# A change to a kernel

A Trainium2 kernel in Tile. Each change is traced through the code before it is run; then its result is given, and at the end why.

## The inputs

From the reference program:

~~~python
D_MODEL = 1024
BATCH = 1
SEQ = 1024
DEPTH = 1
D_MIX = 2 * D_MODEL
D_A = D_MIX // 2
D_B = D_MIX - D_A
A_GROUPS = 8
A_GROUP_DIM = D_A // A_GROUPS
A_CHUNK = 128
B_HEADS = 4
B_DK = D_B // 2 // B_HEADS
B_DV = D_B // B_HEADS
B_GATE_RANK = 16
B_GATE_TAU = 16.0
B_CHUNK = 64
D_IN = 3 * D_A + 2 * B_HEADS * B_DK + 2 * D_B + B_GATE_RANK
EPS = 1e-6
_first_inputs = first_inputs
_narrow_inputs = first_inputs
D_PLE = 256
M_HEADS = 4
M_HEAD_DIM = 128
M_WIDTH = M_HEADS * M_HEAD_DIM
M_CONV = 5
M_CHUNK = 64
N_GATE = 4 * M_HEADS
A_HEADS = 8
A_KV_HEADS = 2
A_HEAD_DIM = 64
A_WIDTH = A_HEADS * A_HEAD_DIM
A_KV_WIDTH = A_KV_HEADS * A_HEAD_DIM
A_GROUP = A_HEADS // A_KV_HEADS
WINDOW = 128
A_BLOCK = 128
MIX_WIDTH = M_WIDTH + A_WIDTH
IN_WIDTH = 4 * M_WIDTH + N_GATE + A_WIDTH + 2 * A_KV_WIDTH
D_FF = ((-(-8 * D_MODEL // 3) + 255) // 256) * 256
ALPHA = (2 * DEPTH) ** 0.25
BETA = (8 * DEPTH) ** -0.25
LN_EPS = 1e-5
MH_EPS = 1e-6
_first_inputs_2 = second_inputs
def setup_inputs(seed=0):
    out = dict(first_inputs(seed))
    for name, value in second_inputs(seed + 1).items():
        if name != "x":
            out[name + "_2"] = value
    for name, value in third_inputs(seed + 2).items():
        if name != "x":
            out[name + "_3"] = value
    return out
def setup_inputs(seed=0):
    import zlib
    import numpy as np
    out = dict(_drawn_inputs(seed))
    spreads = {}
    factors = {}
    for name, (base, spread) in spreads.items():
        noise = np.random.default_rng([zlib.crc32(name.encode()), seed]).standard_normal(out[name].shape)
        drawn = base * np.exp(spread * noise) if base else spread * noise
        out[name] = __import__('jax').numpy.asarray(drawn.astype(out[name].dtype))
    for name, factor in factors.items():
        out[name] = (out[name] * factor).astype(out[name].dtype)
    return out
~~~

## The kernel

This version passes the check below. Parts that the changes do not touch are left out, as marked.

~~~python
import math
from contextlib import ExitStack
import numpy as np
import concourse.bass as bass
import concourse.tile as tile
from concourse import mybir
from concourse.masks import make_identity
F32 = mybir.dt.float32
F32R = mybir.dt.float32r
U32 = mybir.dt.uint32
AF = mybir.ActivationFunctionType
ALU = mybir.AluOpType
AX = mybir.AxisListType
PSUM = bass.MemoryType.PSUM
DRAM = bass.MemoryType.DRAM
S = 1024
D = 1024
P = 128
NT = S // P
KT = D // P
KP = 2
NW = 6
PASS = 0.64
class Core:
    def __init__(self, ctx, tc):
        self.tc = tc
        self.nc = nc = tc.nc
        self.const = ctx.enter_context(tc.tile_pool(reuse_waits="tile", name="const", bufs=1))
        self.wpool = ctx.enter_context(tc.tile_pool(reuse_waits="tile", name="wpool", bufs=NW))
        self.rawpool = ctx.enter_context(tc.tile_pool(reuse_waits="tile", name="rawpool", bufs=2))
        self.tpool = ctx.enter_context(tc.tile_pool(reuse_waits="tile", name="tpool", bufs=4))
        self.ps_mm = ctx.enter_context(tc.tile_pool(name="ps_mm", bufs=2, space=PSUM))
        self.ps_tr = ctx.enter_context(tc.tile_pool(name="ps_tr", bufs=2, space=PSUM))
        self.ps_mx = ctx.enter_context(tc.tile_pool(name="ps_mx", bufs=3, space=PSUM))
        self.ps_pv = ctx.enter_context(tc.tile_pool(name="ps_pv", bufs=1, space=PSUM))
        self.dram = ctx.enter_context(tc.tile_pool(name="scratch", bufs=1, space=DRAM))
        self.idn = self.const.tile([P, P], F32, name="idn", tag="idn")
        make_identity(nc, self.idn)
        self.expo = self.const.tile([P, 64], F32, name="expo", tag="expo")
        nc.vector.memset(self.expo, -0.5)
        self.small = ctx.enter_context(tc.tile_pool(reuse_waits="tile", name="small", bufs=4))
    def rsqrt(self, ap, n, parts=P):
        self.nc.gpsimd.tensor_tensor(ap, ap, self.expo[:parts, :n], op=ALU.pow)
    def piece(self, src, n=512, kp=KP, scale=None, scale2=1.0):
        nc = self.nc
        w = self.wpool.tile([P, 2, kp, n], F32R, name="w", tag="w")
        raw = self.rawpool.tile([P, kp, n], F32, name="wraw", tag="wraw")
        nc.sync.dma_start(raw, src)
        if scale is None:
            nc.scalar.copy(w[:, 1], raw)
            nc.vector.tensor_sub(w[:, 0], raw, w[:, 1].bitcast(F32))
        else:
            for k in range(kp):
                nc.scalar.activation(w[:, 1, k], raw[:, k], AF.Copy, scale=scale[:, k:k + 1])
                nc.vector.scalar_tensor_tensor(
                    w[:, 0, k], raw[:, k], scale[:, k:k + 1], w[:, 1, k].bitcast(F32),
                    op0=ALU.mult, op1=ALU.subtract)
        return w
    def slab(self, src, k0=0, k1=KT, c0=0, n=512, kp=KP, scale=None):
        out = []
        for k in range(k0, k1, kp):
            w = self.piece(src[:, k:k + kp, c0:c0 + n], n, kp,
                           None if scale is None else scale[:, k - k0:k - k0 + kp])
            for j in range(kp):
                out.append((w[:, 1, j], w[:, 0, j]))
        return out
    def new_T(self, kt=KT):
        hi, lo = [], []
        for h in range(2):
            hi.append(self.tpool.tile([P, kt, 512], F32R, name="Thi", tag="T"))
            lo.append(self.tpool.tile([P, kt, 512], F32R, name="Tlo", tag="T"))
        return hi, lo
    def put_T(self, T, m, src, k0=0, kt=KT):
        nc = self.nc
        hi, lo = T[0][m // 4], T[1][m // 4]
        cs = slice((m % 4) * P, (m % 4) * P + P)
        for j in range(0, kt, 4):
            nk = min(4, kt - j)
# ... lines 79 to 98 stand in the diff
    def fm_steps(self, T, W, half, ps, c0, n, k0=0, every=3):
        nc = self.nc
        hi, lo = T[0][half], T[1][half]
        K = len(W)
        for k in range(K):
            wh, wl = W[k][0][:, c0:c0 + n], W[k][1][:, c0:c0 + n]
            nc.tensor.matmul(ps, wh, hi[:, k0 + k], start=k == 0, stop=False)
            nc.tensor.matmul(ps, wh, lo[:, k0 + k], start=False, stop=False)
            nc.tensor.matmul(ps, wl, hi[:, k0 + k], start=False, stop=k == K - 1)
            if k % every == every - 1 and k < K - 1:
                yield PASS * every, 0.0
    def fm(self, *a, **k):
        run(self.fm_steps(*a, **k))
    def mm_ps(self, parts=P, n=512):
        t = self.ps_mm.tile([P, 512], F32, name="mm", tag="mm")
        return t[:parts, :n]
    def mx_ps(self):
        return self.ps_mx.tile([P, 512], F32, name="mx", tag="mx")
    def bc_row(self, pool, src, n=D, tag=None, bufs=None):
        t = pool.tile([P, n], F32, name="bc", tag=tag, **({} if bufs is None else {"bufs": bufs}))
        self.nc.sync.dma_start(t, src.to_broadcast([P, n]))
        return t
    def ln_stats(self, src, n, st, scale=1.0, eps=1e-6):
# ... lines 122 to 124 left out
        for j in range(nb):
            nc.vector.bn_stats(bn[:, j], src[:, j * (n // nb):(j + 1) * (n // nb)])
        nc.vector.bn_aggr(st, bn)
        nc.vector.tensor_scalar(st[:, 1:2], st[:, 1:2], eps, scale, op0=ALU.add, op1=ALU.mult)
        self.rsqrt(st[:, 1:2], 1)
def run(gen):
    for _ in gen:
        pass
def chain(*gens):
    for g in gens:
        yield from g
def after(ready, gen):
    while not ready():
        yield 0.0, 2.0
    yield from gen
class Stream:
    def __init__(self, gen, total):
        self.gen, self.total, self.spent, self.ready, self.over = gen, total, 0.0, 0.0, False
    def step(self, t):
        r = next(self.gen, StopIteration)
        if r is StopIteration:
            self.over = True
            return t
        self.spent += r[0]
        self.ready = t + r[0] + r[1]
        return t + r[0]
def weave(*streams, back=()):
    goal = {id(s): (0.0, s.total) for s in streams}
    goal.update({id(s): (s.spent, max(share, 0.1)) for s, share in back})
    for s in [*streams, *(s for s, _ in back)]:
        s.ready = 0.0
    t = 0.0
    while any(not s.over for s in streams):
        live = [s for s in [*streams, *(s for s, _ in back)] if not s.over]
        ready = [s for s in live if s.ready <= t] or [min(live, key=lambda s: s.ready)]
        s = min(ready, key=lambda s: (s.spent - goal[id(s)][0]) / goal[id(s)][1])
        t = s.step(max(t, s.ready))
def block1(c, i, x1_out):
    nc, tc = c.nc, c.tc
    EPS = 1e-6
    cols, rows = i["cols"], i["rows"]
    with ExitStack() as ctx:
        pc = ctx.enter_context(tc.tile_pool(reuse_waits="tile", name="b1c", bufs=1))
        stage = ctx.enter_context(tc.tile_pool(reuse_waits="tile", name="b1s", bufs=2))
        a_scr = c.dram.tile([NT, P, D], F32, name="a_scr", tag="a_scr")
        b_scr = c.dram.tile([NT, P, D], F32, name="b_scr", tag="b_scr")
        sctx = ExitStack()
        ps_ = sctx.enter_context(tc.tile_pool(reuse_waits="tile", name="b1p", bufs=2))
        preb = c.bc_row(ps_, rows["pre"], tag="pre", bufs=1)
        T = c.new_T()
        for m in range(NT):
            xt = ps_.tile([P, D], F32, name="xt", tag="xt")
            nc.sync.dma_start(xt, i["x"][m])
            jk = ps_.tile([P, D], F32, name="xs", tag="xs")
            ss = c.small.tile([P, 1], F32, name="ss", tag="ss")
            nc.scalar.activation(jk, xt, AF.Square, accum_out=ss)
            nc.vector.tensor_scalar(ss, ss, 1.0 / D, EPS, op0=ALU.mult, op1=ALU.add)
# ... lines 182 to 195 left out
        W = c.slab(i["w_lr"], n=16, kp=8)
        for half in range(2):
# ... lines 198 to 200 left out
        with ExitStack() as actx:
            pa = actx.enter_context(tc.tile_pool(reuse_waits="tile", name="b1a", bufs=1))
# ... lines 203 to 207 left out
                pt = c.ps_tr.tile([P, 4, P], F32, name="pt", tag="tr")
# ... lines 209 to 214 left out
            for j in range(2):
                W = c.slab(i["w_av"][j])
# ... lines 217 to 225 left out
            for j in range(2):
                W = c.slab(i["w_au"][j])
# ... lines 228 to 242 left out
            for j in range(2):
                W = c.slab(i["w_ag"][j])
# ... lines 245 to 253 left out
        with ExitStack() as gctx:
            pg = gctx.enter_context(tc.tile_pool(reuse_waits="tile", name="b1g", bufs=2))
# ... lines 256 to 295 left out
            def project(h, e1, e2, al):
                W = c.slab(i["w_qkv"][h])
# ... lines 298 to 317 left out
            def attend(h, qe, ke, qa, v, al):
                nonlocal nsc
                o = pg.tile([P, NT, 256], F32, name="o", tag="o", bufs=1)
                ss = pg.tile([P, NT], F32, name="oss", tag="oss")
# ... lines 322 to 329 left out
                    kt = c.ps_tr.tile([P, 4, P], F32, name="pt", tag="tr")
# ... lines 331 to 362 left out
            def gate_out(h, o, ss):
                W = c.slab(i["w_bg"][h], n=256, kp=4)
# ... lines 365 to 380 left out
        with ExitStack() as octx:
            po_ = octx.enter_context(tc.tile_pool(reuse_waits="tile", name="b1o", bufs=1))
            acc = [po_.tile([P, D], F32, name=f"acc{m}", tag=f"acc{m}") for m in range(NT)]
            postb = c.bc_row(po_, rows["post"], tag="postb")
            for part, scr in enumerate((a_scr, b_scr)):
                T = c.new_T()
                for m in range(NT):
                    xt = po_.tile([P, D], F32, name="xt", tag="xt", bufs=2)
                    nc.sync.dma_start(xt, scr[m])
                    c.put_T(T, m, xt)
                for j in range(2):
                    W = c.slab(i["w_out"][j], k0=8 * part, k1=8 * part + 8, scale=bng if part else None)
# ... lines 393 to 401 left out
            for m in range(NT):
                xt = po_.tile([P, D], F32, name="xt", tag="xt", bufs=2)
                nc.sync.dma_start(xt, i["x"][m])
                jk = po_.tile([P, D], F32, name="xs", tag="xs", bufs=2)
                ss = c.small.tile([P, 1], F32, name="ss", tag="ss")
# ... lines 407 to 414 left out
ALPHA = 2.0 ** 0.25
# ... lines 416 to 423 left out
def mlstm(c, i, T, mix_scr):
    nc, tc = c.nc, c.tc
    cols = i["cols"]
    with ExitStack() as ctx:
        pc = ctx.enter_context(tc.tile_pool(reuse_waits="tile", name="m_c", bufs=1))
# ... lines 429 to 449 left out
        with ExitStack() as rctx:
            pr = rctx.enter_context(tc.tile_pool(reuse_waits="tile", name="m_r", bufs=1))
            W = c.slab(i["w2_gates"], n=P, kp=8)
# ... lines 453 to 508 left out
                pt = c.ps_tr.tile([P, NT, 36], F32, name="pt", tag="tr")
# ... lines 510 to 512 left out
        pg = ctx.enter_context(tc.tile_pool(reuse_waits="tile", name="m_g", bufs=1))
# ... lines 514 to 519 left out
        def project(h):
            W = c.slab(i["w2_head"][h])
# ... lines 522 to 545 left out
        def mix(h, q, k, v1, to):
# ... lines 547 to 590 left out
            C = None
            for n in range(NT):
# ... lines 593 to 597 left out
                pt = c.ps_tr.tile([P, 4, P], F32, name="pt", tag="tr")
# ... lines 599 to 602 left out
                C = step(0, n, C, w[0][:, n], kf)
            C = None
            for n in range(NT - 1, -1, -1):
                C = step(1, n, C, w[1][:, n], kb[:, n])
# ... lines 607 to 624 left out
def window_attention(c, i, T, mix_scr, qkv):
    nc, tc = c.nc, c.tc
    q, k, v = qkv
    with ExitStack() as ctx:
        pa = ctx.enter_context(tc.tile_pool(reuse_waits="tile", name="w_a", bufs=2))
# ... lines 630 to 644 left out
        for n in range(NT):
            b0, b1 = max(n - 1, 0), min(n + 2, NT)
            nk = (b1 - b0) * P
# ... lines 648 to 652 left out
            for h in range(8):
                lo = 64 * (h // 4)
# ... lines 655 to 662 left out
                pt = c.ps_tr.tile([P, 4, P], F32, name="pt", tag="tr")
# ... lines 664 to 678 left out
def block2(c, i, T, x1_scr, x3_scr):
    nc, tc = c.nc, c.tc
    cols, rows = i["cols"], i["rows"]
    mix_scr = c.dram.tile([NT, P, D], F32, name="mix_scr", tag="mix_scr")
    with ExitStack() as ctx:
        pq = ctx.enter_context(tc.tile_pool(reuse_waits="tile", name="w_q", bufs=1))
# ... lines 685 to 687 left out
        W = c.slab(i["w2_akv"], n=256, kp=4)
        for half in range(2):
# ... lines 690 to 696 left out
        W = c.slab(i["w2_aq"])
        q = [pq.tile([P, S], F32, name=f"aq{f}") for f in range(4)]
        for half in range(2):
# ... lines 700 to 704 left out
    with ExitStack() as ctx:
        po = ctx.enter_context(tc.tile_pool(reuse_waits="tile", name="b2o", bufs=1))
        acc = [po.tile([P, D], F32, name=f"acc{m}", tag=f"acc{m}") for m in range(NT)]
        T3 = c.new_T()
        T4 = c.new_T()
        with ExitStack() as wctx:
            stage = wctx.enter_context(tc.tile_pool(reuse_waits="tile", name="b2s", bufs=2))
            mng = stage.tile([P, 4], F32, name="mng", bufs=1)
            nc.sync.dma_start(mng, cols["mlstm_norm_g_2"])
            g1 = c.bc_row(stage, rows["ln1_g_2"], tag="g1", bufs=1)
            b1 = c.bc_row(stage, rows["ln1_b_2"], tag="b1", bufs=1)
            for m in range(NT):
                xt = stage.tile([P, D], F32, name="xt", tag="xt")
# ... lines 718 to 720 left out
            for j in range(2):
                W = c.slab(i["w2_out"][j], k0=0, k1=4, scale=mng) + c.slab(i["w2_out"][j], k0=4, k1=8)
                for m in range(NT):
                    ps = c.mm_ps()
                    c.tm(T3, W, m, ps, 0, 512)
                    a = acc[m][:, j * 512:(j + 1) * 512]
                    nc.vector.scalar_tensor_tensor(a, a, ALPHA, ps, op0=ALU.mult, op1=ALU.add)
            for m in range(NT):
                st = c.small.tile([P, 2], F32, name="st", tag="st")
                c.ln_stats(acc[m], D, st, eps=1e-5)
                ln_apply(c, acc[m], st, g1, b1)
                c.put_T(T4, m, acc[m])
        with ExitStack() as fctx:
            pf = fctx.enter_context(tc.tile_pool(reuse_waits="tile", name="b2f", bufs=2))
            def up(g):
                W = c.slab(i["w2_ffn_in"][g])
                hid = ([], [])
                for half in range(2):
                    hh = pf.tile([P, 2, 512], F32R, name="hh", tag=f"hh{half}")
                    hl = pf.tile([P, 2, 512], F32R, name="hl", tag=f"hl{half}")
                    for f in range(2):
                        pg = c.mm_ps()
# ... lines 743 to 745 left out
                        pu = c.mm_ps()
                        c.fm(T4, W, half, pu, 256 + f * P, P)
                        nc.vector.tensor_mul(sg, sg, pu)
                        nc.scalar.copy(hh[:, f], sg)
# ... lines 750 to 753 left out
            def down(g, hid):
                W = [c.slab(i["w2_ffn_out"][j], k0=2 * g, k1=2 * g + 2) for j in range(2)]
                for m in range(NT):
                    for j in range(2):
                        ps = c.mm_ps()
                        c.tm(hid, W[j], m, ps, 0, 512)
                        a = acc[m][:, j * 512:(j + 1) * 512]
                        if g == 0:
                            nc.vector.scalar_tensor_tensor(a, a, ALPHA, ps, op0=ALU.mult, op1=ALU.add)
# ... lines 763 to 769 left out
        with ExitStack() as lctx:
            pl = lctx.enter_context(tc.tile_pool(reuse_waits="tile", name="b2l", bufs=1))
            ph, plo = [], []
            for half in range(2):
# ... lines 774 to 777 left out
                nc.scalar.copy(h_, raw)
# ... lines 779 to 782 left out
            rb = {r: c.bc_row(pl, rows[r], tag=r) for r in ("ln2_g_2", "ln2_b_2", "ln_in_g_3", "ln_in_b_3")}
            for j in range(2):
                W = c.slab(i["w2_ple_gate"][j])
                Wp = c.slab(i["w2_ple_proj"][j], k0=0, k1=2)
                for m in range(NT):
                    ps = c.mm_ps()
                    c.tm(T4, W, m, ps, 0, 512)
                    tg = pl.tile([P, 512], F32, name="tg", tag="tg", bufs=2)
                    nc.scalar.activation(tg, ps, AF.Tanh, scale=0.5)
                    ps = c.mm_ps()
                    c.tm(PT, Wp, m, ps, 0, 512)
                    nc.vector.scalar_tensor_tensor(tg, tg, 1.0, ps, op0=ALU.add, op1=ALU.mult)
                    a = acc[m][:, j * 512:(j + 1) * 512]
                    nc.vector.scalar_tensor_tensor(a, tg, 0.5, a, op0=ALU.mult, op1=ALU.add)
            T5 = c.new_T()
            for m in range(NT):
                for g, b in (("ln2_g_2", "ln2_b_2"), ("ln_in_g_3", "ln_in_b_3")):
                    st = c.small.tile([P, 2], F32, name="st", tag="st")
                    c.ln_stats(acc[m], D, st, eps=1e-5)
                    ln_apply(c, acc[m], st, rb[g], rb[b])
                nc.sync.dma_start(x3_scr[m], acc[m])
                c.put_T(T5, m, acc[m])
# ... lines 805 to 810 stand in the diff
    names = ("gc", "ngc", "b", "nb", "be", "kd", "eg")
    out = {n: pc.tile([P, NT, 8], F32, name="c_" + n, tag="c_" + n) for n in names}
    R = 36
    with ExitStack() as ctx:
        pr = ctx.enter_context(tc.tile_pool(reuse_waits="tile", name="g_r", bufs=1))
        alog = pr.tile([P, 1], F32, name="alog")
        nc.sync.dma_start(alog, cols["a_log_3"])
        dtb = pr.tile([P, 1], F32, name="dtb")
        nc.sync.dma_start(dtb, cols["dt_bias_3"])
        nc.scalar.activation(alog, alog, AF.Exp)
        nc.vector.tensor_scalar_mul(alog, alog, -1.0)
        W = c.slab(i["w3_ab"], n=P, kp=8)
# ... lines 823 to 828 left out
        for half in range(2):
            ps = c.mm_ps()
# ... lines 831 to 838 left out
        nc.scalar.activation(t1, t1, AF.Exp, scale=-1.0)
        nc.scalar.activation(t1, t1, AF.Ln, bias=1.0)
        nc.vector.scalar_tensor_tensor(ga, ga, 0.0, t1, op0=ALU.max, op1=ALU.add)
# ... lines 842 to 845 left out
        nc.vector.tensor_tensor_scan(gc, rs, ga, 0.0, op0=ALU.mult, op1=ALU.add)
        nc.scalar.activation(gb, gb, AF.Tanh, scale=0.5)
        nc.vector.tensor_scalar(gb, gb, 1.0, 0.5, op0=ALU.add, op1=ALU.mult)
        gv = gc.rearrange("p (n c) -> p n c", c=64)
        nc.vector.tensor_sub(t1.rearrange("p (n c) -> p n c", c=64), gv[:, :, 63:64].to_broadcast([R, 16, 64]), gv)
# ... lines 851 to 862 left out
        nc.sync.dma_start(gl, l_scr.rearrange("a b -> (a b)")[None, :].to_broadcast([P, 8 * 16]))
        nc.sync.dma_start(g_scr[0:4], gc[0:4])
        for src, dst in ((gc, "gc"), (gb, "b"), (be, "be"), (rs, "eg"), (t1, "kd")):
            tt = pr.tile([R, S], F32, name="tt", tag="tt", bufs=2)
            nc.vector.tensor_copy(tt[0:32], src[0:32])
            nc.vector.tensor_copy(tt[32:36][:, ::-1], src[32:36])
            if dst == "gc":
                nc.sync.dma_start(g_scr[4:8], tt[32:36])
            pt = c.ps_tr.tile([P, NT, 36], F32, name="pt", tag="tr")
            for n in range(NT):
                nc.tensor.transpose(pt[:, n], tt[:, n * P:(n + 1) * P], c.idn[:R, :R])
            for d in range(2):
                ds_, ps_ = slice(4 * d, 4 * d + 4), slice(32 * d, 32 * d + 4)
                nc.vector.tensor_copy(out[dst][:, :, ds_], pt[:, :, ps_])
                if dst in ("gc", "b"):
                    nc.vector.tensor_scalar_mul(out["n" + dst][:, :, ds_], pt[:, :, ps_], -1.0)
    return out
class Gdn:
    def __init__(self, c, i, T, pc):
# ... lines 882 to 887 stand in the diff
        self.g_scr = c.dram.tile([8, S], F32, name="g_scr", tag="g_scr")
        self.l_scr = c.dram.tile([8, 16], F32, name="l_scr", tag="l_scr")
        self.rq = pc.tile([P, 4, NT], F32, name="rq")
        self.convw = pc.tile([P, 5, 12], F32, name="convw3")
        nc.sync.dma_start(self.convw, i["cols"]["conv_w_3"])
        self.ones = pc.tile([P, 1], F32, name="ones")
        nc.vector.memset(self.ones, 1.0)
        self.gl = pc.tile([P, 8, 16], F32, name="gl")
        self.cols = gdn_gates(c, i, T, pc, self.g_scr, self.l_scr, self.gl)
    def zslab(self, stage):
        c, nc = self.c, self.c.nc
        W = c.slab(self.i["w3_z"])
        for m in range(NT):
            ps = c.mm_ps()
            yield from c.tm_steps(self.T, W, m, ps, 0, 512)
            z = stage.tile([P, 512], F32, name="z", tag="nGr")
            nc.scalar.activation(z, ps, AF.Silu)
            nc.sync.dma_start(self.z_scr[m], z)
            yield 2 * PASS, 0.0
    def masks(self, pool):
# ... lines 908 to 918 left out
        for d in range(2):
            for h in range(4):
                nc.sync.dma_start(self.rec_d[d, h][:, :, 0:P].rearrange("m p n -> p m n"),
                                  zero[:, None, :].to_broadcast([P, NT, P]))
    def stage1(self, h, pool, raws):
        c, nc, T = self.c, self.c.nc, self.T
        W = c.slab(self.i["w3_qkv"][h], n=384)
        fmt = []
        for j in range(3):
            raw = raws[(3 * h + j) % len(raws)]
            for half in range(2):
                ps = c.mm_ps()
                yield from c.fm_steps(T, W, half, ps, j * P, P)
                nc.scalar.copy(raw[:, 2 + half * 512:514 + half * 512], ps)
                yield 2 * PASS, 0.0
            cv = pool.tile([P, S], F32, name="cv", tag=f"cv{j}")
            f = j * 4 + h
            nc.scalar.activation(cv, raw[:, 0:S], AF.Copy, scale=self.convw[:, 0, f:f + 1])
            for t in range(1, 5):
                nc.vector.scalar_tensor_tensor(cv, raw[:, t:t + S], self.convw[:, t, f:f + 1], cv,
                                               op0=ALU.mult, op1=ALU.add)
            nc.scalar.activation(cv, cv, AF.Silu)
            fmt.append(cv)
        self.projected.add(h)
# ... lines 943 to 946 left out
        pn = c.mx_ps()
        for j, t in enumerate((q, k)):
            for half in range(2):
                sq = pool.tile([P, 512], F32, name="sq", tag="z")
                nc.scalar.activation(sq, t[:, half * 512:half * 512 + 512], AF.Square)
                for m in range(4):
                    x = j * NT + half * 4 + m
                    nc.tensor.matmul(pn[:, x:x + 1], sq[:, m * P:(m + 1) * P], self.ones, start=True, stop=True)
        nc.vector.tensor_scalar_add(rr.rearrange("p a b -> p (a b)"), pn[:, :2 * NT], 1e-6)
        c.rsqrt(rr.rearrange("p a b -> p (a b)"), 2 * NT)
        nc.vector.tensor_scalar_mul(self.rq[:, h], rr[:, 0], P ** -0.5)
        cl = self.cols
        yield 0.3, 6.0
        def decays(m):
            gr = pool.tile([P, 2, 2 * P], F32, name="gr", tag="gr")
            ts = slice(m * P, (m + 2) * P)
            nc.sync.dma_start(gr, self.g_scr.rearrange("(d h) n -> h d n", d=2)[h, None, :, ts].to_broadcast([P, 2, 2 * P]))
            gm = pool.tile([P, 3, 2, P], F32, name="gm", tag="gm", bufs=2)
            gv = gr.rearrange("p d (x n) -> p d x n", n=P)
            for x in range(2):
                nc.gpsimd.tensor_add(gm[:, 0:2, x], gv[:, 0, None, x].to_broadcast([P, 2, P]), self.mAQ)
            nc.gpsimd.tensor_add(gm[:, 2], gv[:, 1], self.mB[:, None, :].to_broadcast([P, 2, P]))
# ... lines 969 to 975 left out
            pv = c.ps_tr.tile([P, 4, P], F32, name="pt", tag="tr")
# ... lines 977 to 981 left out
            pt = c.ps_tr.tile([P, 4, P], F32, name="pt", tag="tr")
# ... lines 983 to 988 left out
            pt = c.ps_tr.tile([P, 4, P], F32, name="pt", tag="tr")
# ... lines 990 to 1012 left out
    def invert(self, b, pool):
        c, nc = self.c, self.c.nc
        X = pool.tile([P, 32, 32], F32, name="iX", tag="iX")
        pr = pool.tile([P, 16 * 31], F32, name="ip", tag="ip")
        where = [(d, hh, k, ((d * 2 + hh) * 4 + k) * 8) for d in range(2) for hh in range(2) for k in range(4)]
        for d, hh, k, p0 in where:
            nc.sync.dma_start(X[p0:p0 + 8], self.rec_d[d, 2 * b + hh][:, 32 * k:32 * k + 32,
                                                                     P + 32 * k:P + 32 * k + 32])
        nc.gpsimd.affine_select(X, X, pattern=[[1, 32], [-1, 32]], compare_op=ALU.is_gt, fill=0.0, base=0,
                                channel_multiplier=0)
        nc.gpsimd.memset(X.rearrange("p a b -> p (a b)")[:, 0:1024:33], 1.0)
        for r in range(1, 32):
            row = pool.tile([P, 32], F32, name="irow", tag="irow", bufs=2)
            nc.vector.tensor_copy(row[:, 0:r], X[:, r, 0:r])
            for c0 in range(0, r, 16):
                n = min(16, r - c0)
                v = pr[:, :n * (r - c0)].rearrange("p (a b) -> p a b", a=n)
                nc.vector.tensor_mul(v, X[:, c0:r, c0:c0 + n].rearrange("p j c -> p c j"),
                                     row[:, None, c0:r].to_broadcast([P, n, r - c0]))
                nc.vector.tensor_reduce(X[:, r, c0:c0 + n], v, axis=AX.X, op=ALU.add)
            if r % 4 == 0:
                yield 0.0, 5.0
        for d, hh, k, p0 in where:
            nc.sync.dma_start(self.rec_d[d, 2 * b + hh][:, 32 * k:32 * k + 32, 32 * k:32 * k + 32], X[p0:p0 + 8])
        yield 0.0, 0.0
# ... lines 1038 to 1044 left out
    def scan(self, h, d, pool, O, seen, done):
# ... lines 1046 to 1058 left out
        def prep(m, rs_, xl):
# ... lines 1060 to 1064 left out
            yield 0.0
            pP = c.ps_tr.tile([P, 512], F32, name="pt", tag="tr")[:, :64]
            nc.tensor.matmul(pP, L, halves(XT, 32), start=True, stop=True)
            Pm = self.Pz[d, h % 2]
            for b in (slice(0, P),) if d else (slice(0, 32), slice(64, 96)):
                nc.scalar.copy(halves(Pm, 32)[b], pP[b].rearrange("p (a b) -> p a b", b=32))
            kd = L
            (nc.scalar.mul if d else nc.gpsimd.tensor_scalar_mul)(kd, k, cl["kd"][:, m, r:r + 1])
            nc.scalar.activation(k, k, AF.Copy, scale=cl["be"][:, m, r:r + 1])
            yield 0.11
            pZ = c.ps_tr.tile([P, 512], F32, name="pt", tag="tr")[:, :64]
# ... lines 1076 to 1082 left out
            yield 0.11
            pt = c.ps_tr.tile([P, 512], F32, name="pt", tag="tr")
            nc.tensor.matmul(pt[:, 0:P], F, v, start=True, stop=True)
            nc.tensor.matmul(pt[:, P:2 * P], k, F, start=True, stop=True)
            if d == 0:
                nc.scalar.copy(v, pt[:, 0:P])
            else:
                nc.scalar.activation(v, pt[:, 0:P], AF.Copy, scale=cl["b"][:, m, r:r + 1])
            nc.vector.tensor_copy(rs_[:, 0:384].rearrange("p (a b) -> p a b", b=192)[:, :, 0:64],
                                  pt[:, P:2 * P].rearrange("p (a b) -> p a b", b=64))
            yield 0.43
        nxt = load(0)
        O = O(h)
        yield 0.0, 3.0
        for cost in prep(*nxt):
            yield cost, 1.0
        for n in range(NT):
# ... lines 1100 to 1105 left out
            for x in range(2):
# ... lines 1107 to 1109 left out
                if St is None:
                    nc.gpsimd.memset(o, 0.0)
                else:
# ... lines 1113 to 1115 left out
                    nc.vector.scalar_tensor_tensor(u[me], ps[me, 0:P], s, u[me], op0=ALU.mult, op1=ALU.add)
                    e = cl["eg"][me, m, r:r + 1]
                    if (h, m, j) in seen:
                        nc.vector.scalar_tensor_tensor(o, ps[ot, 0:P], e, o, op0=ALU.mult, op1=ALU.add)
                    else:
                        nc.scalar.activation(o, ps[ot, 0:P], AF.Copy, scale=e)
                seen.add((h, m, j))
                yield 0.21 + next(more, 0.0), 1.2
# ... lines 1124 to 1128 left out
                if St is None:
                    nc.vector.tensor_copy(Sn, ps[:, 0:P])
                else:
                    nc.vector.scalar_tensor_tensor(Sn, St, self.gl[:, r, 2 * m + j:2 * m + j + 1], ps[:, 0:P],
                                                   op0=ALU.mult, op1=ALU.add)
                St = Sn
                if x:
                    nc.vector.tensor_add(O[:, m], O[:, m], ps[:, P:2 * P])
                yield 0.21 + 0.21 * x + next(more, 0.0), 1.2
        done(h)
    def scans(self, hs, pool, mix_scr):
        c, nc = self.c, self.c.nc
        O, seen, left = {}, set(), {h: 2 for h in hs}
        def out(h):
            if h not in O:
                O[h] = pool.tile([P, NT, P], F32, name="O", tag=f"O{h % 2}")
            return O[h]
        def done(h):
            left[h] -= 1
# ... lines 1148 to 1153 stand in the diff
                nc.scalar.activation(jk, o[:, m], AF.Square, accum_out=ss[:, m:m + 1])
            rq = self.rq[:, h]
            t = pool.tile([P, NT], F32, name="gt", tag="gt")
            nc.vector.tensor_mul(t, rq, rq)
            nc.vector.tensor_mul(ss, ss, t)
# ... lines 1159 to 1171 stand in the diff
        self.colm = pc.tile([P, 3, 32], F32, name="colm")
        nc.sync.dma_start(self.colm, i["k_colmask"])
    def vslab(self, pool):
        c, nc = self.c, self.c.nc
        W = c.slab(self.i["w3_nav"])
        for m in range(NT):
            if m % 4 == 0:
                v = pool.tile([P, 4, 512], F32, name="nvs", tag="nV")
            ps = c.mm_ps()
            yield from c.tm_steps(self.T, W, m, ps, 0, 512)
            nc.scalar.copy(v[:, m % 4], ps)
            if m % 4 == 3:
                nc.sync.dma_start(self.v_scr[(m - 3) * P:(m + 1) * P].rearrange("(x p) n -> p x n", p=P), v)
            yield 2 * PASS, 0.0
    def stream(self, p, pool, mix_scr):
        c, nc, T = self.c, self.c.nc, self.T
        W = c.slab(self.i["w3_naqk"][p], n=256, kp=4)
        q = pool.tile([P, S], F32, name="nq", tag="nq")
        k = pool.tile([P, S], F32, name="nk", tag="nk")
        for half in range(2):
            sl = slice(half * 512, half * 512 + 512)
            ps = c.mm_ps()
            yield from c.fm_steps(T, W, half, ps, 0, P)
            nc.scalar.mul(q[:, sl].rearrange("p (j r c) -> p r j c", j=4, r=8),
                          ps.rearrange("p (r j c) -> p r j c", r=8, j=4), 0.125)
            yield 2 * PASS, 0.0
            ps = c.mm_ps()
# ... lines 1199 to 1204 stand in the diff
            for j in range(4):
                nc.sync.dma_start(V[32 * r:32 * r + 32, :, j], vs[r, NA_SPAN[j]:NA_SPAN[j] + 32])
        o = pool.tile([P, 8, 2, 64], F32, name="no", tag="no")
        kr0, nr = (0, 4), (11, 12)
        def biases(e, half):
            t = pool.tile([P, 12, 48], F32, name="nGr", tag="nGr")
            n = nr[half]
            r0 = 4 if half == 0 else 0
            nc.sync.dma_start(t[:, :n], self.i["rpb_q"][2 * p + e][:, r0:r0 + n])
            nc.gpsimd.tensor_add(t[:, :n], t[:, :n], self.rowm[:, half, :n, None].to_broadcast([P, n, 48]))
            bb = []
            for kind, s0 in enumerate((16, 8, 0)):
                b = pool.tile([P, 12, 32], F32, name="nB", tag="nB", bufs=3)
                nc.gpsimd.tensor_add(b[:, :n], t[:, :n, s0:s0 + 32],
                                     self.colm[:, kind, None, :].to_broadcast([P, n, 32]))
# ... lines 1220 to 1222 left out
        def scores(i):
            e, half, j = i // 8, i // 4 % 2, i % 4
            lo, x = 64 * e, i % 8
# ... lines 1226 to 1231 left out
            nk = n * 32
            ps = c.mx_ps()
            qv = q[lo:lo + 64, x * P:(x + 1) * P]
            kv = k.rearrange("p (r c) -> p r c", c=64)[lo:lo + 64, kr0[half]:kr0[half] + n, NA_SPAN[j]:NA_SPAN[j] + 32]
            nc.tensor.matmul(ps[:, :nk], qv, kv, start=True, stop=True)
            s = pool.tile([P, 384], F32, name="ns", tag="ns", bufs=3)
            nc.vector.tensor_tensor_reduce(s[:, :nk], ps[:, :nk], st["B"][(0, 1, 1, 2)[j]], 1.0, -3e38,
                                           op0=ALU.add, op1=ALU.max, accum_out=mx[:, x:x + 1])
            nc.vector.tensor_scalar_mul(nm[:, x:x + 1], mx[:, x:x + 1], -1.0)
            nc.scalar.activation(s[:, :nk], s[:, :nk], AF.Exp, bias=nm[:, x:x + 1], accum_out=sm[:, x:x + 1])
            return s, nk
        def turn(s, nk):
            pt = c.ps_tr.tile([P, 4, P], F32, name="pt", tag="tr")
            pT = pool.tile([P, 3, P], F32, name="npT", tag="npT", bufs=2)
            for g in range(3):
                w = min(P, nk - g * P)
                nc.tensor.transpose(pt[:w, g], s[:, g * P:g * P + w], c.idn)
            if nk == 384:
                nc.scalar.copy(pT, pt[:, 0:3])
            else:
                nc.scalar.copy(pT[:, 0:2], pt[:, 0:2])
                nc.scalar.copy(pT[:96, 2], pt[:96, 2])
            return pT, nk
        def weigh(i, pT, nk):
            e, half, j, x = i // 8, i // 4 % 2, i % 4, i % 8
            lo = 64 * e
# ... lines 1258 to 1260 left out
            for g in range(3):
                w = min(P, nk - g * P)
                nc.tensor.matmul(pv[:, x * 64:(x + 1) * 64], pT[:w, g],
                                 V[:w, kr0[half] // 4 + g, j, lo:lo + 64], start=g == 0, stop=g == 2)
# ... lines 1265 to 1268 left out
            nc.scalar.copy(oe, pv.rearrange("p (a b) -> p a b", b=64))
            nc.vector.reciprocal(sm, sm)
            sq = pool.tile([P, 64], F32, name="nsq", tag="nsq")
            ss = pool.tile([P, 8], F32, name="nss", tag="nss")
            for y in range(8):
                nc.scalar.activation(sq, oe[:, y], AF.Square, accum_out=ss[:, y:y + 1])
            nc.vector.tensor_mul(ss, ss, sm)
            nc.vector.tensor_mul(ss, ss, sm)
            nc.vector.tensor_scalar(ss, ss, 1.0 / 64, 1e-6, op0=ALU.mult, op1=ALU.add)
            c.rsqrt(ss, 8)
            nc.vector.tensor_mul(ss, ss, sm)
            nc.vector.tensor_mul(oe, oe, ss[:, :, None].to_broadcast([P, 8, 64]))
        A, B = None, None
        for i in range(18):
            if B is not None:
                weigh(i - 2, *B)
# ... lines 1285 to 1291 stand in the diff
                                  o[:, half * 4 + j].rearrange("p a b -> p (a b)"))
def block3(c, i, T, x3_scr, out):
# ... lines 1294 to 1301 stand in the diff
            return stack.enter_context(tc.tile_pool(reuse_waits="tile", name=name, bufs=1, side=side))
        pi = pool(ctx, "gi", "left")
        pn = pool(ctx, "na", "left")
        with ExitStack() as gctx:
            p1 = pool(gctx, "g1", "right")
            gdn.masks(p1)
            raws = []
            for r in range(2):
                t = p1.tile([P, S + 4], F32, name=f"raw{r}", tag=f"raw{r}")
                nc.gpsimd.memset(t[:, 0:2], 0.0)
                nc.gpsimd.memset(t[:, S + 2:S + 4], 0.0)
                raws.append(t)
            g = gdn.stage1(0, p1, raws)
            for _ in range(18):
                next(g)
            weave(Stream(g, 6), Stream(na.vslab(pn), 41))
            staged = set()
            def stages():
# ... lines 1320 to 1359 stand in the diff
                c.put_T(T4, m, acc[m])
        pf = ctx.enter_context(tc.tile_pool(reuse_waits="tile", name="b3f", bufs=2))
        b1c = pf.tile([P, 32], F32, name="b1c", bufs=1)
        nc.sync.dma_start(b1c, cols["b1_3"])
        def up(g):
            W = c.slab(i["w3_1"][g], n=256, kp=4)
            hid = ([], [])
            for half in range(2):
                hh = pf.tile([P, 2, 512], F32R, name="hh", tag=f"hh{half}")
                hl = pf.tile([P, 2, 512], F32R, name="hl", tag=f"hl{half}")
                for f in range(2):
                    ps = c.mm_ps()
# ... lines 1372 to 1376 left out
                    nc.scalar.copy(hh[:, f], r)
# ... lines 1378 to 1381 left out
        b2b = c.bc_row(pf, rows["b2_3"], tag="b2b", bufs=1)
        g2 = c.bc_row(pf, rows["ln2_g_3"], tag="g2", bufs=1)
        l2 = c.bc_row(pf, rows["ln2_b_3"], tag="l2", bufs=1)
        def down(g, hid):
            W = [c.slab(i["w3_2"][j], k0=2 * g, k1=2 * g + 2) for j in range(2)]
            for m in range(NT):
                if g == 1:
                    nc.gpsimd.tensor_add(acc[m], acc[m], b2b)
                for j in range(2):
                    ps = c.mm_ps()
                    c.tm(hid, W[j], m, ps, 0, 512)
                    a = acc[m][:, j * 512:(j + 1) * 512]
                    if g == 0:
                        nc.vector.scalar_tensor_tensor(a, a, ALPHA, ps, op0=ALU.mult, op1=ALU.add)
                    else:
                        nc.vector.tensor_add(a, a, ps)
                if g == NFF3 - 1:
                    st = c.small.tile([P, 2], F32, name="st", tag="st")
                    c.ln_stats(acc[m], D, st, eps=1e-5)
                    ln_apply(c, acc[m], st, g2, l2)
                    nc.sync.dma_start(out[m], acc[m])
# ... lines 1403 to 1407 left out
def _pack(w, n):
    K, C = w.shape
    return w.reshape(K // P, P, C // n, n).transpose(2, 1, 0, 3)
# ... lines 1411 to 1421 left out
    for half in range(2):
# ... lines 1423 to 1430 left out
def _layout(a):
    cat = np.concatenate
    o = {}
    o["x"] = a["x"].reshape(NT, P, D)
# ... lines 1435 to 1494 left out
def layers(tc, ins, out):
# ... lines 1496 to 1498 left out
    with ExitStack() as ctx:
        c = Core(ctx, tc)
        x1 = c.dram.tile([NT, P, D], F32, name="x1_scr", tag="x1_scr")
        x3 = c.dram.tile([NT, P, D], F32, name="x3_scr", tag="x3_scr")
        T = block1(c, i, x1)
        T = block2(c, i, T, x1, x3)
# ... lines 1505 to 1517 left out
~~~

## The check

Each version is built for the chip and then run in the instruction-level simulator with its race detector on. The run must end, and the outputs must be finite and agree with the reference within bounds. A version can fail by a data race, a semaphore race, a deadlock, NaN or inf, wrong values, a read of memory that it has not written, or a refusal by the build. The simulator fills memory that was never written with NaN and refuses most reads of bytes that still belong to an earlier tile. Tile gives a tile its slot at its first write; tiles of one tag take their slots in the order in which the code first writes them, while other ready work may be reordered; a deadlock over slots is found when the kernel is built.

## Change 1, to the kernel above

~~~diff
--- before.py
+++ after.py
@@ -79,20 +79,22 @@
             pt = self.ps_tr.tile([P, 4, P], F32, name="pt", tag="tr")
             for k in range(nk):
                 nc.tensor.transpose(pt[:, k], src[:, (j + k) * P:(j + k + 1) * P], self.idn)
-            h = hi[:, k0 + j:k0 + j + nk, cs]
-            nc.scalar.copy(h, pt[:, :nk])
-            nc.vector.tensor_sub(lo[:, k0 + j:k0 + j + nk, cs], pt[:, :nk], h.bitcast(F32))
-    def tm_steps(self, T, W, m, ps, c0, n, k0=0, start=True, stop=True, every=3):
+            self.part(hi[:, k0 + j:k0 + j + nk, cs], lo[:, k0 + j:k0 + j + nk, cs], pt[:, :nk])
+    def part(self, hi, lo, src):
+        self.nc.scalar.copy(hi, src)
+        self.nc.vector.tensor_sub(lo, src, hi.bitcast(F32))
+    def tm_steps(self, T, W, m, ps, c0, n, ks=None, start=True, stop=True, every=3):
         nc = self.nc
         hi, lo = T[0][m // 4], T[1][m // 4]
         cs = slice((m % 4) * P, (m % 4) * P + P)
         K = len(W)
-        for k in range(K):
-            wh, wl = W[k][0][:, c0:c0 + n], W[k][1][:, c0:c0 + n]
-            nc.tensor.matmul(ps, hi[:, k0 + k, cs], wh, start=start and k == 0, stop=False)
-            nc.tensor.matmul(ps, hi[:, k0 + k, cs], wl, start=False, stop=False)
-            nc.tensor.matmul(ps, lo[:, k0 + k, cs], wh, start=False, stop=stop and k == K - 1)
-            if k % every == every - 1 and k < K - 1:
+        for x in range(K):
+            k = x if ks is None else ks[x]
+            wh, wl = W[x][0][:, c0:c0 + n], W[x][1][:, c0:c0 + n]
+            nc.tensor.matmul(ps, hi[:, k, cs], wh, start=start and x == 0, stop=False)
+            nc.tensor.matmul(ps, hi[:, k, cs], wl, start=False, stop=False)
+            nc.tensor.matmul(ps, lo[:, k, cs], wh, start=False, stop=stop and x == K - 1)
+            if x % every == every - 1 and x < K - 1:
                 yield PASS * every * max(n, 256) / 512, 0.0
     def tm(self, *a, **k):
         run(self.tm_steps(*a, **k))
@@ -805,6 +807,7 @@
     return T5
 NFF3 = 16
 NA_SPAN = (0, 8, 24, 32)
+EARLY = (0, 1, 4, 5, 6)
 def gdn_gates(c, i, T, pc, g_scr, l_scr, gl):
     nc, tc = c.nc, c.tc
     cols = i["cols"]
@@ -882,6 +885,7 @@
         self.c, self.i, self.T = c, i, T
         nc = c.nc
         self.projected = set()
+        self.done = {}
         self.rec_s = c.dram.tile([4, NT, P, 3 * P], F32, name="rec_s", tag="rec_s")
         self.rec_d = c.dram.tile([2, 4, NT, P, 3 * P], F32, name="rec_d", tag="rec_d")
         self.z_scr = c.dram.tile([NT, P, 512], F32, name="z_scr", tag="z_scr")
@@ -1148,6 +1152,8 @@
             if left[h]:
                 return
             o = O[h]
+            z = self.zpool.tile([P, NT, P], F32, name="zt", tag="iX")
+            nc.sync.dma_start(z, self.z_scr[:, :, h * P:(h + 1) * P].rearrange("m p n -> p m n"))
             ss = pool.tile([P, NT], F32, name="gss", tag="gss")
             jk = pool.tile([P, P], F32, name="gjk", tag="XT", bufs=4)
             for m in range(NT):
@@ -1159,13 +1165,17 @@
             nc.vector.tensor_scalar(ss, ss, 1.0 / P, 1e-6, op0=ALU.mult, op1=ALU.add)
             c.rsqrt(ss, NT)
             nc.vector.tensor_mul(ss, ss, rq)
-            nc.vector.tensor_mul(o, o, ss[:, :, None].to_broadcast([P, NT, P]))
-            nc.sync.dma_start(mix_scr[:, :, h * P:(h + 1) * P].rearrange("m p n -> p m n"), o)
+            for m in range(NT):
+                nc.vector.scalar_tensor_tensor(o[:, m], o[:, m], ss[:, m:m + 1], z[:, m], op0=ALU.mult, op1=ALU.mult)
+            self.done[h] = o
+            if h < 2:
+                nc.sync.dma_start(mix_scr[:, :, h * P:(h + 1) * P].rearrange("m p n -> p m n"), o)
         return [(self.scan(h, d, pool, out, seen, done), 13.6) for h in hs for d in range(2)]
 class Na:
     def __init__(self, c, i, T, pc):
         self.c, self.i, self.T = c, i, T
         nc = c.nc
+        self.projected, self.done = set(), {}
         self.v_scr = c.dram.tile([S, 512], F32, name="v_scr", tag="v_scr")
         self.rowm = pc.tile([P, 2, 12], F32, name="rowm")
         nc.sync.dma_start(self.rowm, i["k_rowmask"])
@@ -1199,6 +1209,7 @@
             yield from c.fm_steps(T, W, half, ps, P, P)
             nc.scalar.copy(k[:, sl], ps)
             yield 2 * PASS, 1.0
+        self.projected.add(p)
         V = pool.tile([P, 4, 4, P], F32, name="nV", tag="nV")
         vs = self.v_scr[:, p * P:(p + 1) * P].rearrange("(g r c) n -> r c g n", c=64, r=4)
         for r in range(4):
@@ -1285,7 +1296,8 @@
             B = turn(*A) if A is not None else None
             A = scores(i) if i < 16 else None
             yield 1.28, 2.3
-        for half in range(2):
+        self.done[p] = o
+        for half in range(2 if p < 3 else 0):
             for j in range(4):
                 dst = mix_scr.rearrange("m p n -> (m p) n").rearrange("(a c) n -> a c n", c=64)
                 nc.sync.dma_start(dst[8 * half:8 * half + 8, 16 * j:16 * j + 16, 512 + p * P:512 + (p + 1) * P],
@@ -1294,8 +1306,11 @@
     nc, tc = c.nc, c.tc
     cols, rows = i["cols"], i["rows"]
     mix_scr = c.dram.tile([NT, P, D], F32, name="mix3", tag="mix3")
+    y_scr = c.dram.tile([NT, P, D], F32, name="y3", tag="y3")
     with ExitStack() as ctx:
         pc = ctx.enter_context(tc.tile_pool(reuse_waits="tile", name="b3c", bufs=1))
+        ng = pc.tile([P, 8], F32, name="ng")
+        nc.sync.dma_start(ng, cols["mixnorm_3"])
         gdn = Gdn(c, i, T, pc)
         na = Na(c, i, T, pc)
         def pool(stack, name, side):
@@ -1320,40 +1335,71 @@
                 for h in (1, 2, 3):
                     yield from gdn.stage1(h, p1, raws)
                     staged.add(h)
-            near = Stream(chain(*(na.stream(p, pn, mix_scr) for p in range(4))), 170)
-            weave(Stream(stages(), 110), Stream(after(lambda: 1 in staged, gdn.invert(0, pi)), 1), back=[(near, 85)])
+            weave(Stream(stages(), 110), Stream(after(lambda: 1 in staged, gdn.invert(0, pi)), 1),
+                  Stream(chain(*(na.stream(p, pn, mix_scr) for p in (0, 1))), 85))
         p3 = pool(ctx, "g3", "right")
         gdn.consts3(p3)
+        gdn.zpool = pi
         scans = zip(gdn.scans((0, 1), p3, mix_scr), gdn.scans((2, 3), p3, mix_scr))
-        gate = Stream(gdn.zslab(pn), 41)
-        weave(*[Stream(chain(x, y), n + k) for (x, n), (y, k) in scans], Stream(gdn.invert(1, pi), 1), near, gate)
+        def out_early():
+            for m in range(NT):
+                xt = pi.tile([P, 640], F32, name="xt", tag="iX")
+                nc.sync.dma_start(xt[:, 0:256], mix_scr[m][:, 0:256])
+                nc.sync.dma_start(xt[:, 256:], mix_scr[m][:, 512:896])
+                c.put_T(T3, m, xt, 0, 2)
+                c.put_T(T3, m, xt[:, 256:], 4, 3)
+                yield 0.6, 0.5
+            for j in range(2):
+                W = [w for a, b in ((0, 2), (4, 6), (6, 7))
+                     for w in c.slab(i["w3_out"][j], k0=a, k1=b, kp=b - a, scale=ng[:, a:b])]
+                for m in range(NT):
+                    y = pi.tile([P, 512], F32, name="y", tag=("iX", "ip")[m % 2])
+                    nc.sync.dma_start(y, x3_scr[m][:, j * 512:(j + 1) * 512])
+                    ps = c.mm_ps()
+                    yield from c.tm_steps(T3, W, m, ps, 0, 512, ks=EARLY)
+                    nc.vector.scalar_tensor_tensor(y, y, ALPHA, ps, op0=ALU.mult, op1=ALU.add)
+                    nc.sync.dma_start(y_scr[m][:, j * 512:(j + 1) * 512], y)
+                    yield 2 * PASS, 0.0
+        T3 = None
+        def out_gated():
+            nonlocal T3
+            while 3 not in na.projected or not {0, 1} <= gdn.done.keys() or 2 not in na.done:
+                yield 0.0, 2.0
+            T3 = c.new_T()
+            yield from out_early()
+        weave(*[Stream(chain(x, y), n + k) for (x, n), (y, k) in scans], Stream(gdn.invert(1, pi), 1),
+              Stream(gdn.zslab(pn), 41),
+              Stream(chain(*(na.stream(p, pn, mix_scr) for p in (2, 3))), 85), Stream(out_gated(), 56))
+        for h in (2, 3):
+            for half in range(2):
+                pt = c.ps_tr.tile([P, 4, P], F32, name="pt", tag="tr")
+                for x in range(4):
+                    nc.tensor.transpose(pt[:, x], gdn.done[h][:, 4 * half + x], c.idn)
+                c.part(T3[0][half][:, h], T3[1][half][:, h], pt.rearrange("p a b -> p (a b)"))
+        for half in range(2):
+            pt = c.ps_tr.tile([P, 4, 8, 16], F32, name="pt", tag="tr")
+            for j in range(4):
+                nc.tensor.transpose(pt[:, j].rearrange("p a b -> p (a b)"),
+                                    na.done[3][:, half * 4 + j].rearrange("p a b -> p (a b)"), c.idn)
+            hi, lo = (t[half][:, 7].rearrange("p (r j c) -> p j r c", j=4, c=16) for t in T3)
+            c.part(hi, lo, pt)
     with ExitStack() as ctx:
         po = ctx.enter_context(tc.tile_pool(reuse_waits="tile", name="b3o", bufs=1))
         acc = [po.tile([P, D], F32, name=f"acc{m}", tag=f"acc{m}") for m in range(NT)]
-        T3 = c.new_T()
         T4 = c.new_T()
         with ExitStack() as wctx:
-            stage = wctx.enter_context(tc.tile_pool(reuse_waits="tile", name="b3s", bufs=2))
-            ng = stage.tile([P, 8], F32, name="ng", bufs=1)
-            nc.sync.dma_start(ng, cols["mixnorm_3"])
-            g1 = c.bc_row(stage, rows["ln1_g_3"], tag="g1", bufs=1)
-            b1 = c.bc_row(stage, rows["ln1_b_3"], tag="b1", bufs=1)
+            stage = wctx.enter_context(tc.tile_pool(reuse_waits="tile", name="b3s", bufs=1))
+            g1 = c.bc_row(stage, rows["ln1_g_3"], tag="g1")
+            b1 = c.bc_row(stage, rows["ln1_b_3"], tag="b1")
+            W = [[w for a, b in ((2, 4), (7, 8))
+                  for w in c.slab(i["w3_out"][j], k0=a, k1=b, kp=b - a, scale=ng[:, a:b])] for j in range(2)]
             for m in range(NT):
-                xt = stage.tile([P, D], F32, name="xt", tag="xt")
-                nc.sync.dma_start(xt, mix_scr[m])
-                z = stage.tile([P, 512], F32, name="zt", tag="zt")
-                nc.sync.dma_start(z, gdn.z_scr[m])
-                nc.vector.tensor_mul(xt[:, :512], xt[:, :512], z)
-                c.put_T(T3, m, xt)
-                nc.sync.dma_start(acc[m], x3_scr[m])
-            for j in range(2):
-                W = c.slab(i["w3_out"][j], scale=ng)
-                for m in range(NT):
+                nc.sync.dma_start(acc[m], y_scr[m])
+                for j in range(2):
                     ps = c.mm_ps()
-                    c.tm(T3, W, m, ps, 0, 512)
+                    c.tm(T3, W[j], m, ps, 0, 512, ks=(2, 3, 7))
                     a = acc[m][:, j * 512:(j + 1) * 512]
-                    nc.vector.scalar_tensor_tensor(a, a, ALPHA, ps, op0=ALU.mult, op1=ALU.add)
-            for m in range(NT):
+                    nc.vector.tensor_add(a, a, ps)
                 st = c.small.tile([P, 2], F32, name="st", tag="st")
                 c.ln_stats(acc[m], D, st, eps=1e-5)
                 ln_apply(c, acc[m], st, g1, b1)
~~~

### Trace

1. The diff, in order.
 - `put_T` now calls `part`, which makes the same scalar copy and vector subtract on tag "tr".
 - `tm_steps` replaces `k0` with a list `ks`; W is indexed by x and T by k.
 - `EARLY = (0, 1, 4, 5, 6)` is added, and `done` and `projected` are added on Gdn and Na.
 - `done(h)` in `scans` reads `z_scr` into a [P, 8, 128] tile (tag "iX", pool `pi`) and multiplies by it. Only h < 2 is stored to `mix_scr`.
 - `na.stream` marks projection and completion; p = 3 is not stored.
 - block3 adds `y_scr` and moves `ng`. The NA streams are split (0,1) and (2,3), and `out_early`/`out_gated` are added with T3 on tag "T".
 - After the weave, heads 2, 3 and NA pair 3 are transposed straight into T3. The tail uses `ks=(2, 3, 7)` over `y_scr`.

2. `part` and `tm_steps`. The copy and subtract are the old ones with the slices passed in, and start/stop use x, so the group opens at x = 0 and closes at x = K-1. With `ks=None`, k = x as before. `EARLY` has 5 entries, and the W pieces have 2 + 2 + 1 = 5. The tail has 2 + 1 = 3 against (2, 3, 7). Early covers 0, 1, 4, 5, 6 and the tail 2, 3, 7, so all eight k-tiles are used once. Scale slices: `scale[:, k - k0:...]` is taken on `ng[:, a:b]`, so its base is a and agrees with k0 = a. This closes.

3. `out_early` columns. xt[:, 0:256] holds mix columns 0..255 (heads 0, 1), going to T3 k 0, 1. xt[:, 256:640] holds 512..895 (NA pairs 0..2), going to k 4, 5, 6. Both `mix_scr` sources must be stored earlier in code order. The gate waits for {0,1} in `gdn.done` and 2 in `na.done`. `self.done[h] = o` comes just before its store, but the same generator reaches the store with no yield between, so the gate cannot see the flag without the store. This closes.

4. `ip` and `iX` sizes. z is 8*128*4 = 4096 bytes and X is 32*32*4 = 4096. y is 2048 against ip's 16*31*4 = 1984, a growth of 64 bytes. Negligible.

5. The new read in `done`: `nc.sync.dma_start(z, self.z_scr[:, :, h * P:(h + 1) * P]...)` covers all eight m. Who writes `z_scr`? Only `zslab`: `nc.sync.dma_start(self.z_scr[m], z)`, one m per pass. Before the change the read stood after the whole weave, so zslab was over. Now it stands inside a scan generator, in the same weave as `Stream(gdn.zslab(pn), 41)`. Question: has zslab emitted m = 7 before `done(0)` runs? No condition on the code path tests it.

6. zslab's spending. Per m with K = 8: yields at x = 2 and x = 5 of 0.64*3 = 1.92 each, then 1.28. That is 5.12 per m and 40.96 over eight, with 24 yields. Its stated total of 41 is its true cost. Row m is stored at spent of about 5.12*m + 3.84, so row 7 is stored at about 39.7, or 97 per cent.

7. The scans. zip pairs head 0 with 2 and head 1 with 3: four chains of 13.6 + 13.6 = 27.2. One scan per n: four yields adding 0.21*4 + 0.21 = 1.05, plus prep 0.11 + 0.11 + 0.43 = 0.65; eight n give 13.6. Head 0 is therefore complete when its two chains stand at 13.6/27.2 = 50 per cent, and `done(0)` runs on the next resume of the later one.

8. `weave` picks, among streams with `ready <= t`, the smallest spent/total. If no stream were held by latency, zslab at that point would stand near 50 per cent: 20.5/5.12 = 4 passes, rows 0..3 stored. Can latency put zslab far ahead? It runs out of turn only when no scan and no NA stream is ready.
 - First trips: the scans yield (0.0, 3.0), then four prep yields with 1.0, about 7 units. The NA stream is in its projection, mostly zero latency (`yield PASS*every, 0.0`, and 1.0 only twice), so it is nearly always ready and shares that time.
 - NA projection costs 4*5.12 = 20.5 of 85, or 24 per cent. Through it zslab is seldom forced, so it stays near the others at about 24 per cent.
 - Middle trips: NA yields 1.28 with 2.3 latency. A scan round of four chains at 0.21 or 0.32 each leaves a gap before the first chain's 1.2 runs out; the round at 0.85 each leaves none. That is at most three gaps per n.
 - From 24 to 50 per cent a scan passes about four n, so at most about 12 forced zslab yields of 24 even if NA fills none: 24 + 50 = 74 per cent.

9. Even that generous bound has zslab in pass 5 or 6 of 0..7 when `done(0)` is traced; the balanced figure is pass 4. Could time freeze the scans and let zslab finish? The four scan chains need about 59 units of latency and cost for their first half, while the fair work in that half is about 0.5*(108.8 + 41 + 85) = 117. The scans are bound by shared time, not by latency, so they are not held back. `invert(1)` spends 0 and ends after about eight 5.0 waits, so it frees "iX" without changing the shares.

10. Consequence. Tile orders accesses by the order in which the code traces them. The z DMA precedes the stores of the late rows, so those stores become later writers that must wait for the read. Rows of `z_scr` such as m = 7 are DRAM never written at that point. `z_scr` is a new DRAM tile of this kernel, with zslab its only printed writer. The DMA for head 0 (and then head 1) therefore reads unwritten memory, and `scalar_tensor_tensor(o[:, m], ..., z[:, m], ...)` would carry the NaN fill on.

11. T3 over T. `T3 = c.new_T()` takes the four "T" slots held by T, which zslab also reads, and the gate tests only `na.projected`, `gdn.done` and `na.done`. NA pair 3 is projected near 75 per cent of its stream, when about two zslab passes may remain. T3's first copy into its second half must then wait for those matmuls while its two `pt` tiles hold both "tr" slots, stalling scans and `turn`. Does a cycle form? zslab's matmuls need `ps_mm`, which has two slots and serves `out_early` too, whose tiles may stand ahead of them. T is released only after those matmuls. With passes left a build deadlock is possible, but not shown.

12. After the weave. `gdn.done[2]`, `[3]` and `na.done[3]` are read while `p3` and `pn` are open. The pt view [P, 4, 8, 16] and the target "p j r c" agree, since the row index runs r, j, c with 4*16 = 64 per r. `y_scr` is fully written by `out_early` before the tail reads it. These close.

13. Ranking. The `z_scr` read ahead of its writer follows from the stream totals and happens on any hardware schedule, since trace order is fixed. The slot cycle over "T" would be met earlier, in the build, but is not shown. NaN is the downstream face of the same read. Forecast: the check stops on a read of DRAM that was never written.

Verdict before the run: it reads memory that it has not written, or goes out of bounds (chance of passing: 10 in 100).

### Result

The version produced NaN or inf.

~~~text
NonfiniteError: z_scr_17111 has 32768 nan elements, 25%
~~~

## Trying a fix

Steps 5 and 10 found this fault. One head's slice of z_scr holds 8 * 128 * 128 = 131072 elements; the 32768 NaNs are 25%, two of eight rows not yet stored. A repair can make each scan wait for zslab's last store before calling done(h).

~~~diff
--- before.py
+++ after.py
@@ -887,4 +887,5 @@
         self.projected = set()
         self.done = {}
+        self.gated = False
         self.rec_s = c.dram.tile([4, NT, P, 3 * P], F32, name="rec_s", tag="rec_s")
         self.rec_d = c.dram.tile([2, 4, NT, P, 3 * P], F32, name="rec_d", tag="rec_d")
@@ -908,4 +909,5 @@
             nc.scalar.activation(z, ps, AF.Silu)
             nc.sync.dma_start(self.z_scr[m], z)
+            self.gated = m == NT - 1
             yield 2 * PASS, 0.0
     def masks(self, pool):
@@ -1140,4 +1142,6 @@
                     nc.vector.tensor_add(O[:, m], O[:, m], ps[:, P:2 * P])
                 yield 0.21 + 0.21 * x + next(more, 0.0), 1.2
+        while not self.gated:
+            yield 0.0, 2.0
         done(h)
     def scans(self, hs, pool, mix_scr):
~~~

The flag rises only once row 7 is stored, so every read of z_scr follows its eight writers in code order, and T3 is now written after zslab's matmuls too. zslab waits for no scan, so the polling ends. Both directions wait, which keeps head 2's O behind head 0's. The new risk is a slot deadlock from the changed interleaving, or wrong values that the NaN hid; both look less likely than a pass. Chance of passing: 83 in 100.

The patched version passed the check.

The run confirms that holding `done(h)` until row 7 is stored removes the NaN; no chip ran it. It cures the fault and gives up tracing head ends before `zslab` ends. "each scan wait" asks too much: the first direction leaves at `if left[h]:` without reading, so a wait before the second would do. "keeps head 2's O behind head 0's" is no guarantee: the two scans poll separately. The three hunks were tested together.

## Why change 1 failed

Tile orders the accesses it is given in code order: a read traced before its writer gets no edge from it, and the writer waits for the read instead. The rule comes from the language and the deciding order from the code. Before the change the read of `gdn.z_scr` stood after the whole weave, which ends only when `zslab` is over.

A chip would be harmed (not run): the issued order reads old HBM bytes in place of z.

The trace in hindsight. The forecast named the failing read; the class differs, since the check reported NaN in `z_scr` itself and not, as the verdict and step 13 had it, a read of unwritten memory with NaN only downstream. Steps 5 and 10 decided it: one writer, no gate. Step 9's bound, pass 5 or 6, fits the missing rows. One side detail is false. Step 1, "`done` and `projected` are added on Gdn and Na": `self.projected = set()` already stood in Gdn; only `done` is new there. Step 9's "about eight 5.0 waits" is only loose: r = 4, 8, ..., 28 gives seven.

The build finished, so the deadlock left open in step 11 did not occur in this version. In the patched version the last row of `zslab` is stored before `{0, 1} <= gdn.done.keys()` can hold, so its reads of T all precede `c.new_T()`. Step 8's rate of forced yields was an estimate. Step 9's "so they are not held back" is too strong: six stored rows put `zslab` at 29.44 of 41 or more, 72 per cent, against 50 for the scans, and `weave` picks it that far ahead only while the lagging scans are not ready.

To carry over. When a read of a DRAM scratch moves from after a weave into one of its streams, find the writer's stream and the line that makes the stores it reads come first in code order; shares in `weave` are no such line.
